# Layer-1 differential attention: softmax-ratio work split between VectorE and GpSimd, with tile scheduling re-staggered on all four engines

A Trainium2 kernel in raw Bass, reviewed for correctness before it was run.

## The reference

~~~python
import math
import jax
import jax.numpy as jnp
from jax import lax
import numpy as np
D_MODEL = 1024
BATCH = 1
SEQ = 512
DEPTH = 2
GRID_W = 64
CTX_LEN = 256
N_EVEN = (DEPTH + 1) // 2
N_ODD = DEPTH // 2
FOURIER_GROUPS = 4
FOURIER_DIM = 128
FOURIER_WIDTH = FOURIER_GROUPS * FOURIER_DIM
NA_HEADS = 8
NA_HEAD_DIM = 64
NA_WIDTH = NA_HEADS * NA_HEAD_DIM
NA_KH_MAX = 8
NA_KW = 16
AB_IN = FOURIER_WIDTH + 3 * NA_WIDTH
AB_OUT = FOURIER_WIDTH + NA_WIDTH
DIFF_HEADS = 8
DIFF_HEAD_DIM = 64
DIFF_V_DIM = 2 * DIFF_HEAD_DIM
DIFF_QK_WIDTH = DIFF_HEADS * 2 * DIFF_HEAD_DIM
DIFF_V_WIDTH = DIFF_HEADS * DIFF_V_DIM
ROPE_THETA = 10000.0
Q_BLOCK = 128
MLP_HIDDEN = 4 * D_MODEL
NORM_EPS = 1e-6
SUBLN_EPS = 1e-5
NEG_INF = -1e30
kernel_name = 'hybrid_fourier_natten_diffattn_dit'
def rms_norm(x, g, eps=NORM_EPS):
    xf = x.astype(jnp.float32)
    y = xf * lax.rsqrt(jnp.mean(xf * xf, axis=-1, keepdims=True) + eps)
    return (y * g.astype(jnp.float32)).astype(x.dtype)
def modulate(x, g, shift, scale):
    return rms_norm(x, g) * (1.0 + scale) + shift
def squared_relu_mlp(h, w_in, w_out):
    return jnp.square(jax.nn.relu(h @ w_in)) @ w_out
def to_heads(t, n_heads):
    b, l, _ = t.shape
    return t.reshape(b, l, n_heads, -1).transpose(0, 2, 1, 3)
def dense_attention(q, k, v):
    s = jnp.einsum('bhqd,bhkd->bhqk', q, k).astype(jnp.float32) * (q.shape[-1] ** -0.5)
    p = jax.nn.softmax(s, axis=-1).astype(v.dtype)
    return jnp.einsum('bhqk,bhkd->bhqd', p, v)
def fourier_mix(f):
    b, l, _ = f.shape
    z = f.reshape(b, l, FOURIER_GROUPS, FOURIER_DIM).astype(jnp.float32)
    y = jnp.fft.fft2(z, axes=(1, 3), norm='ortho').real
    return y.reshape(b, l, FOURIER_WIDTH).astype(f.dtype)
def neighbourhood_attention(q, k, v, kc, vc, rpb):
    b, n, _ = q.shape
    h, d, w = NA_HEADS, NA_HEAD_DIM, GRID_W
    rows_n = n // w
    kh = min(NA_KH_MAX, rows_n)
    def grid(t):
        return t.reshape(b, rows_n, w, h, d).transpose(0, 3, 1, 2, 4)
    qg = grid(q) * (d ** -0.5)
    kg, vg = grid(k), grid(v)
    kch, vch = to_heads(kc, h), to_heads(vc, h)
    r = jnp.arange(rows_n)
    col = jnp.arange(w)
    row_start = jnp.clip(r - kh // 2, 0, rows_n - kh)
    key_rows = row_start[:, None] + jnp.arange(kh)
    k_win = kg[:, :, key_rows]
    v_win = vg[:, :, key_rows]
    col_start = jnp.clip(col - NA_KW // 2, 0, w - NA_KW)
    in_win = (col[None, :] >= col_start[:, None]) & (col[None, :] < col_start[:, None] + NA_KW)
    dr = key_rows - r[:, None] + (NA_KH_MAX - 1)
    dc = jnp.clip(col[None, :] - col[:, None], -(NA_KW - 1), NA_KW - 1) + (NA_KW - 1)
    bias = rpb[:, dr[:, None, :, None], dc[None, :, None, :]].astype(jnp.float32)
    s_win = jnp.einsum('bhrqd,bhrjkd->bhrqjk', qg, k_win).astype(jnp.float32) + bias
    s_win = jnp.where(in_win[:, None, :], s_win, NEG_INF)
    s_ctx = jnp.einsum('bhrqd,bhkd->bhrqk', qg, kch).astype(jnp.float32)
    s = jnp.concatenate([s_win.reshape(b, h, rows_n, w, kh * w), s_ctx], axis=-1)
    p = jax.nn.softmax(s, axis=-1).astype(v.dtype)
    p_win = p[..., :kh * w].reshape(b, h, rows_n, w, kh, w)
    p_ctx = p[..., kh * w:]
    o = (jnp.einsum('bhrqjk,bhrjkd->bhrqd', p_win, v_win)
         + jnp.einsum('bhrqk,bhkd->bhrqd', p_ctx, vch))
    return o.transpose(0, 2, 3, 1, 4).reshape(b, n, NA_WIDTH)
def fourier_na_mixer(hl, hc, w_in, w_out, rpb, with_ctx_out):
    splits = [FOURIER_WIDTH, FOURIER_WIDTH + NA_WIDTH, FOURIER_WIDTH + 2 * NA_WIDTH]
    fl, ql, kl, vl = jnp.split(hl @ w_in, splits, axis=-1)
    fc, qc, kc, vc = jnp.split(hc @ w_in, splits, axis=-1)
    yl = jnp.concatenate([fourier_mix(fl), neighbourhood_attention(ql, kl, vl, kc, vc, rpb)], axis=-1) @ w_out
    if not with_ctx_out:
        return yl, None
    oc = dense_attention(to_heads(qc, NA_HEADS), to_heads(kc, NA_HEADS), to_heads(vc, NA_HEADS))
    oc = oc.transpose(0, 2, 1, 3).reshape(hc.shape[0], hc.shape[1], NA_WIDTH)
    yc = jnp.concatenate([fourier_mix(fc), oc], axis=-1) @ w_out
    return yl, yc
def axial_rope(t, rows, cols):
    half = t.shape[-1] // 2
    nf = half // 2
    inv_freq = ROPE_THETA ** (-jnp.arange(nf, dtype=jnp.float32) / nf)
    def rotate(u, pos):
        ang = pos.astype(jnp.float32)[:, None] * inv_freq
        cos = jnp.cos(ang)[:, None, None, :]
        sin = jnp.sin(ang)[:, None, None, :]
        u = u.astype(jnp.float32)
        u1, u2 = u[..., :nf], u[..., nf:]
        return jnp.concatenate([u1 * cos - u2 * sin, u1 * sin + u2 * cos], axis=-1)
    out = jnp.concatenate([rotate(t[..., :half], rows), rotate(t[..., half:], cols)], axis=-1)
    return out.astype(t.dtype)
def diff_attn_core(q, k, v, lam):
    s = jnp.einsum('bhiqd,bhikd->bhiqk', q, k).astype(jnp.float32) * (q.shape[-1] ** -0.5)
    p = jax.nn.softmax(s, axis=-1)
    a = (p[:, :, 0] - lam * p[:, :, 1]).astype(v.dtype)
    return jnp.einsum('bhqk,bhkd->bhqd', a, v)
def diff_attention_mixer(hl, hc, w_qkv, w_out, lq1, lk1, lq2, lk2, subln_g, lam_init, rows, cols, with_ctx_out):
    h, d, dv = DIFF_HEADS, DIFF_HEAD_DIM, DIFF_V_DIM
    def project(x_):
        b_, l_, _ = x_.shape
        q, k, v = jnp.split(x_ @ w_qkv, [DIFF_QK_WIDTH, 2 * DIFF_QK_WIDTH], axis=-1)
        return q.reshape(b_, l_, h, 2, d), k.reshape(b_, l_, h, 2, d), v.reshape(b_, l_, h, dv)
    ql, kl, vl = project(hl)
    qc, kc, vc = project(hc)
    ql, kl = axial_rope(ql, rows, cols), axial_rope(kl, rows, cols)
    lam = (jnp.exp(jnp.sum((lq1 * lk1).astype(jnp.float32)))
           - jnp.exp(jnp.sum((lq2 * lk2).astype(jnp.float32))) + lam_init)
    kc_h = kc.transpose(0, 2, 3, 1, 4)
    vc_h = vc.transpose(0, 2, 1, 3)
    k_all = jnp.concatenate([kc_h, kl.transpose(0, 2, 3, 1, 4)], axis=3)
    v_all = jnp.concatenate([vc_h, vl.transpose(0, 2, 1, 3)], axis=2)
    b, n = hl.shape[0], hl.shape[1]
    nb = n // Q_BLOCK
    q_blocks = ql.reshape(b, nb, Q_BLOCK, h, 2, d).transpose(1, 0, 3, 4, 2, 5)
    ol = lax.map(lambda qb: diff_attn_core(qb, k_all, v_all, lam), q_blocks)
    ol = ol.transpose(1, 0, 3, 2, 4).reshape(b, n, h, dv)
    def head_out(o):
        o = rms_norm(o, subln_g, SUBLN_EPS) * (1.0 - lam_init)
        return o.reshape(o.shape[0], o.shape[1], DIFF_V_WIDTH) @ w_out
    yl = head_out(ol)
    if not with_ctx_out:
        return yl, None
    oc = diff_attn_core(qc.transpose(0, 2, 3, 1, 4), kc_h, vc_h, lam).transpose(0, 2, 1, 3)
    return yl, head_out(oc)
def setup_inputs(seed: int = 0) -> dict:
    key = jax.random.key(seed)
    ks = jax.random.split(key, 22)
    D = D_MODEL
    def nrm(k, shape, scale):
        return jax.random.normal(k, shape, jnp.float32) * scale
    return {
        'x': nrm(ks[0], (BATCH, SEQ, D), 1.0),
        'c': nrm(ks[1], (BATCH, D), 1.0),
        'ctx': nrm(ks[2], (BATCH, CTX_LEN, D), 1.0),
        'c_ctx': nrm(ks[3], (D,), 1.0),
        'w_mod': nrm(ks[4], (DEPTH, D, 6 * D), 0.5 * D ** -0.5),
        'b_mod': nrm(ks[5], (DEPTH, 6 * D), 0.02),
        'norm_mix_g': 1.0 + nrm(ks[6], (DEPTH, D), 0.02),
        'norm_mlp_g': 1.0 + nrm(ks[7], (DEPTH, D), 0.02),
        'w_mlp_in': nrm(ks[8], (DEPTH, D, MLP_HIDDEN), D ** -0.5),
        'w_mlp_out': nrm(ks[9], (DEPTH, MLP_HIDDEN, D), MLP_HIDDEN ** -0.5),
        'w_in_ab': nrm(ks[10], (N_EVEN, D, AB_IN), D ** -0.5),
        'w_out_ab': nrm(ks[11], (N_EVEN, AB_OUT, D), AB_OUT ** -0.5),
        'na_rpb': nrm(ks[12], (N_EVEN, NA_HEADS, 2 * NA_KH_MAX - 1, 2 * NA_KW - 1), 0.1),
        'w_qkv_diff': nrm(ks[13], (N_ODD, D, 2 * DIFF_QK_WIDTH + DIFF_V_WIDTH), D ** -0.5),
        'w_out_diff': nrm(ks[14], (N_ODD, DIFF_V_WIDTH, D), DIFF_V_WIDTH ** -0.5),
        'diff_lq1': nrm(ks[15], (N_ODD, DIFF_HEAD_DIM), 0.1),
        'diff_lk1': nrm(ks[16], (N_ODD, DIFF_HEAD_DIM), 0.1),
        'diff_lq2': nrm(ks[17], (N_ODD, DIFF_HEAD_DIM), 0.1),
        'diff_lk2': nrm(ks[18], (N_ODD, DIFF_HEAD_DIM), 0.1),
        'diff_subln_g': 1.0 + nrm(ks[19], (N_ODD, DIFF_V_DIM), 0.02),
        'final_norm_g': 1.0 + nrm(ks[20], (D,), 0.02),
    }
def reference(x, c, ctx, c_ctx, w_mod, b_mod, norm_mix_g, norm_mlp_g, w_mlp_in, w_mlp_out,
              w_in_ab, w_out_ab, na_rpb, w_qkv_diff, w_out_diff, diff_lq1, diff_lk1, diff_lq2, diff_lk2,
              diff_subln_g, final_norm_g):
    n = x.shape[1]
    t = jnp.arange(n)
    rows, cols = t // GRID_W, t % GRID_W
    c_act = jax.nn.silu(c)
    cc_act = jax.nn.silu(c_ctx)
    xl, xc = x, ctx
    for i in range(DEPTH):
        last = i == DEPTH - 1
        ml = jnp.split((c_act @ w_mod[i] + b_mod[i])[:, None, :], 6, axis=-1)
        mc = jnp.split(cc_act @ w_mod[i] + b_mod[i], 6, axis=-1)
        hl = modulate(xl, norm_mix_g[i], ml[0], ml[1])
        hc = modulate(xc, norm_mix_g[i], mc[0], mc[1])
        j = i // 2
        if i % 2 == 0:
            yl, yc = fourier_na_mixer(hl, hc, w_in_ab[j], w_out_ab[j], na_rpb[j], not last)
        else:
            lam_init = 0.8 - 0.6 * math.exp(-0.3 * i)
            yl, yc = diff_attention_mixer(hl, hc, w_qkv_diff[j], w_out_diff[j], diff_lq1[j], diff_lk1[j],
                                          diff_lq2[j], diff_lk2[j], diff_subln_g[j], lam_init,
                                          rows, cols, not last)
        xl = xl + ml[2] * yl
        xl = xl + ml[5] * squared_relu_mlp(modulate(xl, norm_mlp_g[i], ml[3], ml[4]), w_mlp_in[i], w_mlp_out[i])
        if not last:
            xc = xc + mc[2] * yc
            xc = xc + mc[5] * squared_relu_mlp(modulate(xc, norm_mlp_g[i], mc[3], mc[4]), w_mlp_in[i], w_mlp_out[i])
    return rms_norm(xl, final_norm_g)
_drawn_inputs = setup_inputs
def setup_inputs(seed=0):
    import zlib
    import numpy as np
    out = dict(_drawn_inputs(seed))
    spreads = {}
    factors = {'norm_mix_g': 8.0,
     'norm_mlp_g': 4.524,
     'na_rpb': 8.0,
     'diff_lq1': 6.785,
     'diff_lk1': 8.0,
     'diff_lq2': 7.208,
     'diff_lk2': 200.0,
     'diff_subln_g': 200.0,
     'final_norm_g': 25.963}
    for name, (base, spread) in spreads.items():
        noise = np.random.default_rng([zlib.crc32(name.encode()), seed]).standard_normal(out[name].shape)
        drawn = base * np.exp(spread * noise) if base else spread * noise
        out[name] = jnp.asarray(drawn.astype(out[name].dtype))
    for name, factor in factors.items():
        out[name] = (out[name] * factor).astype(out[name].dtype)
    return out
~~~

## The kernel before

This version passed the check below.

Parts that the change does not touch are left out, as marked.

~~~python
from contextlib import ExitStack, contextmanager
import numpy as np
import concourse.bass as bass
from concourse import mybir
F32 = mybir.dt.float32
F32R = mybir.dt.float32r
ALU = mybir.AluOpType
ACT = mybir.ActivationFunctionType
AX = mybir.AxisListType
P = 128
D = 1024
KT = D // P
LAT, CTX = 512, 256
TOK = LAT + CTX
NT = TOK // P
ROWS, COLS = 8, 64
HEADS, HD = 8, 64
HID_BLOCKS = 4
EPS, SUB_EPS = 1e-6, 1e-5
LAM_INIT = 0.8 - 0.6 * float(np.exp(-0.3))
NEG = -1e30
STAGES = [("f", 4), ("q0", 4), ("k0", 4), ("dft", 5), ("v0", 4), ("out0", 8), ("mlp0", 64),
          ("k1", 8), ("q1", 8), ("v1", 8), ("out1", 8), ("mlp1", 64)]
FIRST, UNITS = {}, 0
# ... lines 25 to 27 left out
SLOTS = 4
AHEAD = 3
WINDOW = [0, 64, 192, 256]
VARIANT = [0, 1, 1, 2]
PE_MODS = 12
RING = 4
MOD_AT = {4 * j: (j, range(0, 4)) for j in range(3)}
MOD_AT |= {4 * j + 1: (j, range(4, 8)) for j in range(3)}
MOD_TURN = {4: 0, 8: 1, 12: 2}
MOD_VS = [2, 1, 1]
HPAIRS = HEADS // 2
HOLD = 12
NTILES = HPAIRS * NT
class Steps:
    def __init__(self, eng, sem):
        self.eng, self.sem, self.n = eng, sem, 0
    def wait(self, ins):
        ins.then_inc(self.sem, 1)
        self.n = self.n + 1
# ... lines 47 to 54 left out
def build(nc, t):
    ctx = ExitStack()
    with ctx:
# ... lines 58 to 187 left out
        ps = ctx.enter_context(nc.psum_tensor("ps", [P, 8, 512], F32))
        ones = ones_r[:].bitcast(F32)
        def sem(name):
            return ctx.enter_context(nc.semaphore(name))
# ... lines 192 to 251 left out
        s_made = sem("s_made")
        m_made = sem("m_made")
        e_made = sem("e_made")
        tr_made = sem("tr_made")
        th_made = sem("th_made")
        pv_made = sem("pv_made")
        ident_ok = sem("ident_ok")
        bh_made = sem("bh_made")
        bl_made = sem("bl_made")
        oh_made = sem("oh_made")
        od_made = sem("od_made")
        ol_made = sem("ol_made")
        rope_read = sem("rope_read")
        rope_done = sem("rope_done")
        kc_out = sem("kc_out")
        v1_out = sem("v1_out")
        v1_dve = sem("v1_dve")
        qh1 = sem("qh1")
        ql1 = sem("ql1")
        kh1 = sem("kh1")
        kl1 = sem("kl1")
        leps_ok = sem("leps_ok")
        s1 = sem("s1")
        first_in = sem("first_in")
        m1 = sem("m1")
        e1 = sem("e1")
        c1 = sem("c1")
        a1 = sem("a1")
        tr1 = sem("tr1")
        th1 = sem("th1")
        pv1 = sem("pv1")
        o1 = sem("o1")
        sub_sq = sem("sub_sq")
        sub_mm = sem("sub_mm")
        sub_sqrt = sem("sub_sqrt")
        sub_rec = sem("sub_rec")
        sub_bc = sem("sub_bc")
        sub_t = sem("sub_t")
        sub_hi = sem("sub_hi")
        sub_lo = sem("sub_lo")
        big_in = [[sem(f"big_in{i}{j}") for j in range(2)] for i in range(4)]
        shift_in = [sem(f"shift_in{j}") for j in range(3)]
        sqp_made = [sem(f"sqp_made{j}") for j in range(2)]
        sqp_summed = [sem(f"sqp_summed{j}") for j in range(2)]
        raw_in = [sem(f"raw_in{i}") for i in range(SLOTS)]
        mod_in = [sem(f"mod_in{i}") for i in range(RING)]
        bias_in = [sem(f"bias_in{i}") for i in range(2)]
        def mod_slot(m):
            if m < 4:
# ... lines 301 to 308 left out
        def span(g):
            return 512 if g % NT < 4 else 256
        def scores_ps(n):
            b = 3 * (n % 2)
            return ps[:, b:b + 3].rearrange("p a b -> p (a b)")
# ... lines 314 to 323 left out
        V_BANK = [0, 1, 2, 3, 6, 7]
        NORM_TOK = [TOK, TOK, TOK, LAT, LAT]
        PAIRS = LAT // 256
        def parts(n):
            return [(xl, 0, slice(0, LAT))] + ([(xc, 1, slice(LAT, TOK))] if n == TOK else [])
        ADDED = {1: 0, 2: 32, 3: 40, 4: 72}
# ... lines 330 to 338 left out
        def _(sp):
# ... lines 340 to 342 left out
            def load_half_mod(m):
                i = mod_slot(m)[0]
                for j in range(2):
                    sl = slice(4 * j, 4 * j + 4)
                    sp.dma_start(mod_w[i][:, sl], t["w_mod"][m][:, sl]).then_inc(big_in[i][j], 16)
            for m in range(4):
                if m == 3:
# ... lines 350 to 412 left out
            for u in range(FIRST["k1"], FIRST["out1"]):
                load_unit(u + SLOTS, u % SLOTS)
            sp.wait_ge(kl1, 2)
            sp.dma_start(oneh[:], t["oneh"]).then_inc(oneh_in, 16)
            sp.wait_ge(kl1, HEADS)
            sp.dma_start(selh[:], t["selh"]).then_inc(oneh_in, 16)
            for u in range(FIRST["out1"], FIRST["mlp1"]):
# ... lines 420 to 430 left out
        def _(pool):
            def low(u, s):
                pool.wait_ge(hi_made, u + 1)
                nc.gpsimd.tensor_tensor(w_lo[:, s], raw[:, s], w_hi[:, s].bitcast(F32),
                                        op=ALU.subtract).then_inc(lo_made, 1)
            def lows(first, last):
                for u in range(first + AHEAD, last + AHEAD):
                    low(u, u % SLOTS)
            def norm(i):
                pool.wait_ge(h_made, KT * i + 1)
                for k in range(1, KT):
                    pool.wait_ge(hh_made, KT * i + k + 1)
                    nc.gpsimd.tensor_tensor(h_lo[:, k, 0:NORM_TOK[i]], tmp_b[:, k % 2, 0:NORM_TOK[i]],
                                            h_hi[:, k, 0:NORM_TOK[i]].bitcast(F32),
                                            op=ALU.subtract).then_inc(h_made, 1)
            def mlp(layer):
                with pool.Fori(0, HID_BLOCKS - 1) as b:
# ... lines 448 to 457 left out
            def bias_masked(hp):
                pool.wait_ge(bias_in[hp % 2], 32 * (hp // 2 + 1))
                for i in range(2):
                    bv = bias[:, hp % 2, i].rearrange("p v (c r) -> p v c r", r=ROWS)
# ... lines 462 to 464 left out
                ins.then_inc(bias_ok, 1)
                pool.wait_ge(bias_ok, hp + 1)
            def bias_low(hp, v):
                for i in range(2):
                    pool.wait_ge(bh_made, 6 * hp + 2 * v + i + 1)
                    nc.gpsimd.tensor_tensor(bias_lo[:, hp % 2, i, v], bias[:, hp % 2, i, v], bias_hi[i][v][:].bitcast(F32),
                                            op=ALU.subtract).then_inc(bl_made, 1)
            def heads_low(hp):
                if hp == 1:
                    pool.wait_ge(unit_done, FIRST["out0"])
                pool.wait_ge(qh_made, hp + 1)
                nc.gpsimd.tensor_tensor(q_lo[hp][:], q0[:, hp], q_hi[hp][:].bitcast(F32), op=ALU.subtract).then_inc(ql_made, 1)
                pool.wait_ge(kh_made, hp + 1)
                nc.gpsimd.tensor_tensor(k_lo[hp][:], k0[:, hp], k_hi[hp][:].bitcast(F32), op=ALU.subtract).then_inc(kl_made, 1)
            def out_low(j):
                hp, sl = j // 3, slice(256 * (j % 3), 256 * (j % 3) + 256)
                pool.wait_ge(oh_made, j + 1)
                nc.gpsimd.tensor_tensor(o0_lo[:, hp, sl], o0_raw[j % 2][:], o0_hi[:, hp, sl].bitcast(F32),
                                        op=ALU.subtract).then_inc(ol_made, 1)
            heads_low(0)
            bias_masked(0)
# ... lines 486 to 494 left out
                    bias_low(hp + 1, 0)
                if hp:
                    out_low(3 * hp - 2)
                if more:
                    heads_low(hp + 1)
                    bias_low(hp + 1, 1)
                if hp:
                    out_low(3 * hp - 1)
                if more:
                    bias_low(hp + 1, 2)
            for j in range(3):
                out_low(3 * HPAIRS - 3 + j)
            lows(FIRST["out0"], FIRST["mlp0"] - 1)
            norm(1)
            lows(FIRST["mlp0"] - 1, FIRST["mlp0"])
            mlp(0)
            norm(2)
            lows(FIRST["k1"] - 1, FIRST["k1"])
            lows(FIRST["k1"], FIRST["out1"] - 1)
            pool.wait_ge(lo_made, FIRST["out1"] + AHEAD - 1)
            def keys_high1(h):
                nc.gpsimd.tensor_copy(akh[h % 2][:], k1[:, h]).then_inc(kh1, 1)
            def queries_high1(h):
                nc.gpsimd.tensor_copy(aqh[h % 2][:], q1[:, h]).then_inc(qh1, 1)
            def keys_low1(h):
                pool.wait_ge(kh1, h + 1)
                for sl in (slice(0, 384), slice(384, TOK)):
                    ins = nc.gpsimd.tensor_tensor(akl[h % 2][:, sl], k1[:, h, sl], akh[h % 2][:, sl].bitcast(F32),
                                                  op=ALU.subtract)
                ins.then_inc(kl1, 1)
            def queries_low1(h):
                pool.wait_ge(qh1, h + 1)
                for sl in (slice(0, 256), slice(256, LAT)):
                    ins = nc.gpsimd.tensor_tensor(aql[h % 2][:, sl], q1[:, h, sl], aqh[h % 2][:, sl].bitcast(F32),
                                                  op=ALU.subtract)
                ins.then_inc(ql1, 1)
            def out_square(m):
                pool.wait_ge(o1, m + 1)
                sl = slice(256 * (m % 2), 256 * (m % 2) + 256)
                ins = nc.gpsimd.tensor_tensor(osq[m // 2][:, sl], o_raw[:, m // 2, sl], o_raw[:, m // 2, sl], op=ALU.mult)
                if m % 2:
                    ins.then_inc(sub_sq, 1)
            pool.wait_ge(unit_done, FIRST["v1"] + 6)
            pool.wait_ge(rope_done, 1)
            queries_high1(0)
            keys_low1(0)
            queries_low1(0)
            lows(FIRST["out1"] - 1, FIRST["out1"])
            pool.wait_ge(lo_made, FIRST["out1"] + AHEAD)
            for h in range(HEADS):
                if h + 1 < HEADS:
                    if h:
                        pool.wait_ge(s1, 8 * h)
                        keys_high1(h + 1)
                    queries_high1(h + 1)
                    keys_low1(h + 1)
                    queries_low1(h + 1)
                if h:
                    out_square(2 * h - 2)
                    out_square(2 * h - 1)
            lows(FIRST["out1"], FIRST["mlp1"] - 1)
            norm(3)
            lows(FIRST["mlp1"] - 1, FIRST["mlp1"])
            mlp(1)
        @block.scalar
        def _(act):
            def high(u, s, n):
                act.wait_ge(raw_in[s], n)
                if not isinstance(u, int) or u >= SLOTS:
                    act.wait_ge(unit_done, u - (SLOTS - 1))
                nc.scalar.activation(w_hi[:, s], raw[:, s], ACT.Copy).then_inc(hi_made, 1)
            def high_u(u):
                high(u, u % SLOTS, 16 * (u // SLOTS + 1))
            def high_b(u, b):
                high(u + 16 * b, u % SLOTS, 64 * b + 16 * (u // SLOTS + 1))
            def squares(i, m):
                if i:
                    act.wait_ge(x_added, ADDED[i] + m + 1)
                if m >= 2:
                    act.wait_ge(sq_summed, 6 * i + m - 1)
                elif i:
                    act.wait_ge(sqp_summed[1], 2 * i)
                for x, _, cols in parts(NORM_TOK[i]):
                    ins = nc.scalar.activation(tmp_b[:, m % 2, cols], x[:, m], ACT.Square)
                ins.then_inc(sq_made, 1)
            def squares_part(i, m, j):
                x, _, cols, tok = part(i, j)
                if i and j == 0:
                    act.wait_ge(first_added, 2 * (i - 1) + m - 5)
                elif i:
                    act.wait_ge(x_added, ADDED[i] + m + 1)
                act.wait_ge(sq_summed, 6 * i + m - 1)
# ... lines 587 to 643 left out
            act.wait_ge(lam_mm, 1)
            nc.scalar.activation(lam_t[:, 2:4], ps[:, 6, 0:2], ACT.Exp).then_inc(lam_exp, 1)
            def half_rows(m):
                bank = mod_banks(m)[0]
# ... lines 648 to 717 left out
            def exps0(g, i):
# ... lines 719 to 722 left out
                nc.scalar.activation(prob0[:, c, 0:w], ps[:, c, 0:w], ACT.Exp, scale=-1.0, bias=stat[:, c:c + 1],
                                     accum_out=stat[:, 4 + c:5 + c]).then_inc(e_made, 1)
            def spread_rows(j):
                act.wait_ge(pv_made, 2 * j + 2)
# ... lines 727 to 772 left out
            for i in range(16):
                u = FIRST["k1"] + i
                high_u(u + AHEAD)
                if i < 8:
                    act.wait_ge(unit_done, u + 1)
                    nc.scalar.activation(k1[:, i, LAT:TOK], ps[:, 2 * (u % 2) + 1, 0:CTX], ACT.Copy).then_inc(kc_out, 1)
            def keys_high1(h):
                if h == 1:
                    act.wait_ge(unit_done, FIRST["out1"])
                nc.scalar.activation(akh[h % 2][:], k1[:, h], ACT.Copy).then_inc(kh1, 1)
            for j in range(2):
                for i in range(4):
                    high_u(FIRST["v1"] + 4 * j + i + AHEAD)
                if j == 0:
                    act.wait_ge(rope_done, 1)
                else:
                    act.wait_ge(unit_done, FIRST["v1"] + 6)
                    keys_high1(0)
                act.wait_ge(unit_done, FIRST["v1"] + 4 * j + 4)
                for n in range(0, NT, 1 + j):
                    nc.scalar.activation(v1[:, n, 512 * j:512 * j + 512], ps[:, V_BANK[n]], ACT.Copy).then_inc(v1_out, 1)
            def turned1(n, j):
                m = n // 2
                act.wait_ge(tr1, 2 * n + j + 1)
                if n % 2 == 0 and j == 0 and m >= 2:
                    act.wait_ge(pv1, m - 1)
                nc.scalar.activation(aturn[m % 2][:, 3 * j:3 * j + 3, P * (n % 2):P * (n % 2) + P],
                                     turn_ps.rearrange("p (c q) -> p c q", c=3), ACT.Copy).then_inc(th1, 1)
            def out_copy(m):
                act.wait_ge(pv1, m + 1)
                nc.scalar.activation(o_raw[:, m // 2, 256 * (m % 2):256 * (m % 2) + 256], out_ps,
                                     ACT.Copy).then_inc(o1, 1)
            def exps(n, i):
                act.wait_ge(m1, 2 * n + 2)
                if n >= 3 and i == 0:
                    act.wait_ge(tr1, 2 * n - 4)
                c = 16 + 2 * (n % 2) + i
                total = stat[:, 22 + n % 3:23 + n % 3] if i else l_first[:, n:n + 1]
                nc.scalar.activation(aprob[:, n % 3, i], scores_ps(n)[:, TOK * i:TOK * i + TOK], ACT.Exp, scale=-1.0,
                                     bias=stat[:, c:c + 1], accum_out=total).then_inc(e1, 1)
            N1 = 4 * HEADS
            keys_high1(1)
            for n in range(N1 + 4):
                for i in range(2):
                    if 2 <= n <= N1 + 1:
                        turned1(n - 2, i)
                    if n < N1:
                        exps(n, i)
                if n >= 5 and n % 2 == 1:
                    out_copy((n - 5) // 2)
                if n == N1 + 1:
                    act.wait_ge(sub_mm, 1)
                    nc.scalar.activation(sub_r[0:HEADS - 1, 0], ps[0:HEADS - 1, 0], ACT.Sqrt,
                                         scale=1.0 / P).then_inc(sub_sqrt, 1)
            act.wait_ge(sub_sq, HEADS - 1)
            act.wait_ge(o1, HEADS * PAIRS)
            nc.scalar.activation(osq[HEADS - 1][:], o_raw[:, HEADS - 1], ACT.Square).then_inc(sub_sq, 1)
            act.wait_ge(sub_mm, 2)
            nc.scalar.activation(sub_last[:, 0], ps[0:1, 1], ACT.Sqrt, scale=1.0 / P).then_inc(sub_sqrt, 1)
            for h in range(HEADS):
                act.wait_ge(sub_t, h + 1)
                nc.scalar.activation(o1_hi[:, h], sub_x[:, h % 2], ACT.Copy, scale=subg[:, 1:2]).then_inc(sub_hi, 1)
            for i in range(8):
                u = FIRST["out1"] + i
                if i < 7:
                    high_u(u + AHEAD)
                if i < 6:
                    squares(3, i)
            tail(3)
            norm(3)
            high_u(FIRST["mlp1"] + AHEAD - 1)
            mlp(1)
        @block.vector
        def _(dve):
            st = Steps(dve, dsteps)
            V = nc.vector
            tt = V.tensor_tensor
            def mod_step(k, target, vs):
                dve.wait_ge(mod_in[k % RING], target)
                w = mod_ring[:, k % RING]
                for v in range(vs):
                    if k == 0:
                        ins = V.tensor_scalar(mod_acc[:, v], w, cact[:, 0, v:v + 1], None, ALU.mult)
                    else:
                        dve.wait_ge(dsteps, st.n + 1 - vs)
                        ins = V.scalar_tensor_tensor(out=mod_acc[:, v], in0=w, scalar=cact[:, k, v:v + 1],
                                                     in1=mod_acc[:, v], op0=ALU.mult, op1=ALU.add)
                    ins.then_inc(dsteps, 1)
                    st.n = st.n + 1
                dve.wait_ge(dsteps, st.n)
                dve.sem_inc(mod_used, 1)
                if k == KT - 1:
                    st.wait(V.tensor_copy(acc_hi[:, 0:vs], mod_acc[:, 0:vs]))
                    tt(acc_lo[:, 0:vs], mod_acc[:, 0:vs], acc_hi[:, 0:vs].bitcast(F32), op=ALU.subtract).then_inc(mod_summed, 1)
            def extract(b, j, vs):
                m = mod_chunk(b, j)
# ... lines 869 to 871 left out
                for v in range(vs):
                    ins = tt(acc[:, v], ps[:, 4 + v].rearrange("p (c q) -> p c q", c=4), idb, op=ALU.mult)
                    ins.then_inc(dsteps, 1)
                    st.n = st.n + 1
                dve.wait_ge(dsteps, st.n)
                st.wait(V.tensor_reduce(modr[:, 0:vs], acc[:, 0:vs], AX.X, ALU.add))
                one = bass.ds(m, 1)
                for v in range(vs):
                    ins = tt(mods[:, one, v, :], modr[:, v:v + 1, :], b_mod[:, one, :], op=ALU.add)
                ins.then_inc(mod_done, 1)
            def scales(i):
                m = 12 * (i // 2) + 2 * (1 + 3 * (i % 2))
                dve.wait_ge(mod_done, m + 2 if i < 2 else 24)
                for v in range(2 if i < 3 else 1):
                    ins = V.scalar_tensor_tensor(out=gs[:, i, v].rearrange("p (a b) -> p a b", a=2),
                                                 in0=mods[:, m:m + 2, v, :], scalar=1.0,
                                                 in1=gains[:, i].rearrange("p (a b) -> p a b", a=2),
                                                 op0=ALU.add, op1=ALU.mult)
                st.wait(ins)
            def sum_squares(i, m):
                n = NORM_TOK[i]
# ... lines 893 to 905 left out
            def norm_root(i, j):
                c0, c1 = part(i, j)[3].start // P, part(i, j)[3].stop // P
                dve.wait_ge(norm_sqrt, 2 * i + j + 1)
                st.wait(V.reciprocal(stat[:, 48 + c0:48 + c1], stat[:, 40 + c0:40 + c1]))
                for c in range(c0, c1):
                    ins = V.tensor_scalar(diag[:, c], ident[:], stat[:, 48 + c:49 + c], None, ALU.mult)
                ins.then_inc(norm_diag, 1)
            def add_part(i, m, j):
# ... lines 914 to 921 left out
                V.scalar_tensor_tensor(out=x[:, m, cols], in0=ps[:, 2 * (u % 2) + j, 0:width(cols)],
                                       scalar=gate((i - 1) // 2, 2 if i % 2 else 5, v, m), in1=x[:, m, cols],
                                       op0=ALU.mult, op1=ALU.add).then_inc(x_added if j else first_added, 1)
            def tail(i):
                add_part(i, 6, 0)
# ... lines 927 to 936 left out
            def norm(i):
                n = NORM_TOK[i]
                for k in range(KT + 1):
# ... lines 940 to 953 left out
                    if k == 1:
                        dve.wait_ge(hh_made, KT * i + 1)
                        tt(h_lo[:, 0, 0:n], tmp_b[:, 0, 0:n], h_hi[:, 0, 0:n].bitcast(F32),
                           op=ALU.subtract).then_inc(h_made, 1)
            def add_x(layer, units, par, i, m, count):
                dve.wait_ge(unit_done, units)
# ... lines 960 to 965 left out
            def hidden(layer, b, i):
# ... lines 967 to 973 left out
                dve.wait_ge(relu_used, a + 1)
                st.wait(V.tensor_copy(hid_hi[:, i, 0:n], tmp_b[:, i % 2, 0:n]))
                tt(hid_lo[:, i, 0:n], tmp_b[:, i % 2, 0:n], hid_hi[:, i, 0:n].bitcast(F32),
                   op=ALU.subtract).then_inc(hid_made, 1)
            def mlp(layer):
                u0 = FIRST[f"mlp{layer}"]
# ... lines 980 to 1007 left out
            dve.sem_inc(mod_used, RING)
            st.wait(V.memset(cact_wide[:], 0.0))
            st.wait(V.memset(mod_acc[:, 0, 0:P], 1.0))
            st.wait(V.tensor_copy(ones_r[:], mod_acc[:, 0, 0:P]))
            V.memset(eps_c[:, 0:1], EPS)
            st.wait(V.memset(eps_c[:, 1:2], SUB_EPS))
            dve.sem_inc(ones_ok, 1)
            dve.wait_ge(consts_in, 16 * 7)
            lam = lam_in[:].rearrange("p (a b) -> p a b", b=2)
            tt(lam_t[0:HD, 0:2], lam[:, :, 0], lam[:, :, 1], op=ALU.mult).then_inc(lam_ok, 1)
            dve.wait_ge(exp_c, 1)
            st.wait(V.tensor_scalar(ctmp[:], ctmp[:], 1.0, None, ALU.add))
            st.wait(V.reciprocal(ctmp[:], ctmp[:]))
            st.wait(tt(cact[:], cond[:], ctmp[:], op=ALU.mult))
            V.tensor_copy(cact_wide[:, :, 0:2], cact[:]).then_inc(cact_ok, 1)
            V.tensor_reduce(group_sum[:], ident[:].rearrange("p (g v) -> p v g", g=4)[:, 0:2], AX.X, ALU.add).then_inc(group_ok, 1)
            V.tensor_scalar(subg[:, 1:2], subg[:, 0:1], 1.0 - LAM_INIT, None, ALU.mult)
            dve.wait_ge(lam_exp, 1)
            st.wait(V.scalar_tensor_tensor(out=lam_t[:, 4:5], in0=lam_t[:, 3:4], scalar=LAM_INIT,
                                           in1=lam_t[:, 2:3], op0=ALU.subtract, op1=ALU.subtract))
            def half_add(m):
# ... lines 1029 to 1044 left out
            for i in range(12):
# ... lines 1046 to 1052 left out
                if i == 4:
                    dve.wait_ge(dft_hi_s, 1)
                    tt(dft_lo[:], dft_raw[:], dft_hi[:].bitcast(F32), op=ALU.subtract).then_inc(dft_lo_s, 1)
                    dve.wait_ge(dft_lo_s, 1)
                if 4 <= i < PE_MODS:
                    half_add(i)
            for n in range(2 * NT):
                sl = slice(2 * (n % 2), 2 * (n % 2) + 2)
                dve.wait_ge(u_hi_s, n + 1)
                tt(u_lo[:, n // 2, sl].rearrange("p g c -> p (g c)"), ps[:, V_BANK[n % 6]],
                   u_hi[:, n // 2, sl].rearrange("p g c -> p (g c)").bitcast(F32), op=ALU.subtract).then_inc(u_lo_s, 1)
            scales(1)
            for g in range(4):
                dve.wait_ge(y_hi_s, g + 1)
                tt(y_lo[:, g, 0:LAT], ps[:, g], y_hi[:, g, 0:LAT].bitcast(F32), op=ALU.subtract).then_inc(y_lo_s, 1)
            for g in range(2):
                dve.wait_ge(y_hi_s, 5 + g)
                sl = slice(2 * g, 2 * g + 2)
                tt(y_lo[:, sl, LAT:TOK], ps[:, 6 + g].rearrange("p (g c) -> p g c", g=2),
                   y_hi[:, sl, LAT:TOK].bitcast(F32), op=ALU.subtract).then_inc(y_lo_s, 1)
            def least(g, i):
                dve.wait_ge(s_made, 2 * g + i + 1)
                c = 2 * (g % 2) + i
                V.tensor_reduce(stat[:, c:c + 1], ps[:, c, 0:span(g)], AX.X, ALU.min).then_inc(m_made, 1)
            def inverse(g):
                dve.wait_ge(e_made, 2 * g + 2)
                if g >= 4:
                    dve.wait_ge(pv_made, g - 3)
                c, r = 4 + 2 * (g % 2), 8 + 2 * (g % 4)
                V.reciprocal(stat[:, r:r + 2], stat[:, c:c + 2]).then_inc(r_made, 1)
            def turned(g, i):
                dve.wait_ge(tr_made, 2 * g + i + 1)
# ... lines 1085 to 1087 left out
            def out_scaled(j):
                dve.wait_ge(rows_out, j + 1)
                tt(o0_raw[j % 2][:], ps[:, 6 + j % 2, 0:256], o0_raw[j % 2][:], op=ALU.mult).then_inc(od_made, 1)
            for g in range(NTILES + 4):
                if g < NTILES:
# ... lines 1093 to 1107 left out
            norm(1)
            mlp(0)
            scales(2)
            norm(2)
            scales(3)
            dve.wait_ge(table_in, 16 * 3)
            swap = [(i + 16) % 32 for i in range(32)]
            for i in range(16):
                u = FIRST["k1"] + i
                src = ps[:, 2 * (u % 2), 0:LAT]
                dst = k1[:, i, 0:LAT] if i < 8 else q1[:, i - 8]
                f = 1.0 if i < 8 else -1.0 / 8
                dve.wait_ge(unit_done, u + 1)
                st.wait(V.stream_shuffle(rt[:, 0], src, swap))
                V.scalar_tensor_tensor(out=rt[:, 1], in0=src, scalar=f, in1=cosb[:], op0=ALU.mult,
                                       op1=ALU.mult).then_inc(rope_read, 1)
                st.wait(V.scalar_tensor_tensor(out=rt[:, 2], in0=rt[:, 0], scalar=f, in1=sinb[:], op0=ALU.mult, op1=ALU.mult))
                dve.wait_ge(rope_read, i + 1)
                st.wait(tt(dst, rt[:, 1], rt[:, 2], op=ALU.add))
            dve.sem_inc(rope_done, 1)
            dve.wait_ge(unit_done, FIRST["out1"])
            for n in range(1, NT, 2):
                V.tensor_copy(v1[:, n, 512:D], ps[:, V_BANK[n]]).then_inc(v1_dve, 1)
            def least1(n):
                for i in range(2):
                    dve.wait_ge(s1, 2 * n + 2)
                    c = 16 + 2 * (n % 2) + i
                    V.tensor_reduce(stat[:, c:c + 1], scores_ps(n)[:, TOK * i:TOK * i + TOK], AX.X, ALU.min).then_inc(m1, 1)
            def ratio(n):
                dve.wait_ge(e1, 2 * n + 2)
                c, d = 22 + n % 3, 28 + 2 * (n % 3)
                st.wait(V.reciprocal(stat[:, d:d + 1], stat[:, c:c + 1]))
                st.wait(V.tensor_scalar(stat[:, d + 1:d + 2], stat[:, d:d + 1], lam_t[:, 4:5], l_first[:, n:n + 1],
                                        ALU.mult, ALU.mult))
            def combine(n):
                d = 29 + 2 * (n % 3)
                V.scalar_tensor_tensor(out=aprob[:, n % 3, 0], in0=aprob[:, n % 3, 1], scalar=stat[:, d:d + 1],
                                       in1=aprob[:, n % 3, 0], op0=ALU.mult, op1=ALU.add).then_inc(a1, 1)
            def eps_terms(n0, n1):
                V.scalar_tensor_tensor(out=l_eps[:, n0:n1], in0=l_first[:, n0:n1], scalar=SUB_EPS * P,
                                       in1=l_first[:, n0:n1], op0=ALU.mult, op1=ALU.mult).then_inc(leps_ok, 1)
            N1 = 4 * HEADS
            least1(0)
            least1(1)
            for n in range(N1):
                ratio(n)
                combine(n)
                if n + 2 < N1:
                    least1(n + 2)
                if n == N1 - 3:
                    eps_terms(0, N1 - 4)
                if n == N1 - 1:
                    eps_terms(N1 - 4, N1)
            dve.wait_ge(sub_sqrt, 1)
            V.reciprocal(sub_r[0:HEADS - 1, 1], sub_r[0:HEADS - 1, 0]).then_inc(sub_rec, 1)
            for h in range(HEADS + 1):
                if h == 3:
                    dve.wait_ge(sub_sqrt, 2)
                    V.reciprocal(sub_last[:, 1], sub_last[:, 0]).then_inc(sub_rec, 1)
                if h < HEADS:
                    dve.wait_ge(sub_bc, h + 1)
                    if h >= 2:
                        dve.wait_ge(sub_lo, h - 1)
                    tt(sub_x[:, h % 2], o_raw[:, h], ps[:, 4 + h % 2], op=ALU.mult).then_inc(sub_t, 1)
                if h >= 1:
                    dve.wait_ge(sub_hi, h)
                    V.scalar_tensor_tensor(out=o1_lo[:, h - 1], in0=sub_x[:, (h - 1) % 2], scalar=subg[:, 1:2],
                                           in1=o1_hi[:, h - 1].bitcast(F32), op0=ALU.mult,
                                           op1=ALU.subtract).then_inc(sub_lo, 1)
            for i in range(6):
                u = FIRST["out1"] + i
                add_x(1, u + 1, u % 2, i, 2, 40 + i)
                if i:
                    sum_squares(3, i - 1)
            tail(3)
            norm(3)
# ... lines 1184 to 1192 left out
        def _(pe):
# ... lines 1194 to 1309 left out
            pe.wait_ge(lam_ok, 1)
            mm(ps[:, 6, 0:2], ones[0:HD, :], lam_t[0:HD, 0:2], start=True, stop=True).then_inc(lam_mm, 1)
            def half_mm(m):
                if m == 0:
# ... lines 1314 to 1397 left out
            def y_free(n):
                pe.wait_ge(y_lo_s, min(n + 1, 4) if n < 4 else n + 1)
            for i in range(4):
                values(FIRST["v0"] + i, i, i == 0, i == 3, y_free if i == 0 else None)
# ... lines 1402 to 1481 left out
            mlp(0)
            unit_pair(FIRST["k1"], FIRST["k1"] % SLOTS, FIRST["k1"] % 2, *h_t, both, lambda: None, h_wait(2))
            for i in range(2, 16):
                u = FIRST["k1"] + i
# ... lines 1486 to 1490 left out
            for j in range(2):
                for i in range(4):
                    values(FIRST["v1"] + 4 * j + i, i, i == 0, i == 3,
                           (lambda n: pe.wait_ge(v1_out, n + 1)) if j == 1 and i == 0 else None)
            def scores1(n):
                h, p = n // 4, n // 4 % 2
                if n % 4 == 0:
                    pe.wait_ge(ql1, h + 1)
                    pe.wait_ge(kl1, h + 1)
                if n >= 2:
                    pe.wait_ge(e1, 2 * n - 2)
# ... lines 1502 to 1522 left out
                score(1, inner[1], 0)
                score(0, outer[0], 2).then_inc(s1, 1)
                score(1, inner[1], 1)
                score(1, inner[1], 2).then_inc(s1, 1)
            def turn1(n, j):
                if j == 0:
                    pe.wait_ge(a1, n + 1)
# ... lines 1530 to 1537 left out
            def weigh1(m, j):
# ... lines 1539 to 1544 left out
                if j:
                    ins.then_inc(pv1, 1)
            def sub_sums(h):
                last = h == HEADS - 1
                pe.wait_ge(sub_sq, h + 1)
                if last:
                    mm(ps[0:1, 1], ones[:, 0:1], osq[h][:], start=True, stop=False)
                else:
                    mm(ps[0:HEADS - 1, 0], oneh[:, h, 0:HEADS - 1], osq[h][:], start=h == 0, stop=False)
                if h >= HEADS - 2:
                    pe.wait_ge(leps_ok, 2 if last else 1)
                    le = l_eps[:].rearrange("p (h t) -> p t h", t=4)
                    for t_ in range(4):
                        tok = slice(P * t_, P * t_ + P)
                        if last:
                            ins = mm(ps[0:1, 1, tok], le[:, t_, h:], ident[:], start=False, stop=t_ == 3)
                        else:
                            ins = mm(ps[0:HEADS - 1, 0, tok], le[:, t_, 0:HEADS - 1], ident[:], start=False, stop=t_ == 3)
                    ins.then_inc(sub_mm, 1)
            N1 = 4 * HEADS
            scores1(0)
            scores1(1)
            pe.wait_ge(v1_dve, 3)
            for _ in range(HOLD):
                mm(ps[:, 7].rearrange("p (c q) -> p c q", c=4), ones_r[:],
                   ones_r[:].unsqueeze(1).broadcast_to([P, 4, P]), start=True, stop=True)
            for n in range(N1 + 1):
                if n + 2 < N1:
                    scores1(n + 2)
                if n >= 1:
                    turn1(n - 1, 1)
                if n >= 3:
                    weigh1((n - 3) // 2, (n - 3) % 2)
                if n == N1 - 1:
                    pe.wait_ge(oneh_in, 32)
                    for h in range(4):
                        sub_sums(h)
                if n == N1:
                    for h in range(4, HEADS - 1):
                        sub_sums(h)
                if n < N1:
                    turn1(n, 0)
            weigh1(N1 // 2 - 1, 0)
            weigh1(N1 // 2 - 1, 1)
            sub_sums(HEADS - 1)
            pe.wait_ge(sub_rec, 1)
            def spread_head(h):
                if h >= 2:
                    pe.wait_ge(sub_t, h - 1)
                if h < HEADS - 1:
                    mm(ps[:, 4 + h % 2], selh[0:HEADS - 1, h], sub_r[0:HEADS - 1, 1], start=True, stop=True).then_inc(sub_bc, 1)
                else:
                    pe.wait_ge(sub_rec, 2)
                    mm(ps[:, 4 + h % 2], ones[0:1, :], sub_last[:, 1], start=True, stop=True).then_inc(sub_bc, 1)
            def head_wait(k):
                if k + 2 < HEADS:
                    spread_head(k + 2)
                pe.wait_ge(sub_lo, k + 1)
            spread_head(0)
            spread_head(1)
            o_t = (lambda k: o1_hi[:, k], lambda k: o1_lo[:, k])
            u = FIRST["out1"]
            unit_pair(u, u % SLOTS, u % 2, *o_t, both[:1], lambda: None, head_wait)
            for i in range(2, 6):
                u = FIRST["out1"] + i
                pe.wait_ge(x_added, 40 + i - 1)
# ... lines 1611 to 1613 left out
_OUT = (P, KT, LAT)
# ... lines 1615 to 1696 left out
def kernel(**inputs):
# ... lines 1698 to 1701 left out
    t = {k: nc.dram_tensor(k + "_dram", v.shape, mybir.dt.from_np(v.dtype), kind="ExternalInput").ap()
         for k, v in data.items()}
    t["out"] = nc.dram_tensor("out_dram", _OUT, F32, kind="ExternalOutput").ap()
# ... lines 1705 to 1711 left out
~~~

## The change

The change shortens VectorE's serial chain for each layer-1 attention tile. The two row minima become one `tensor_reduce`. The λ ratio is split into a VectorE reciprocal (`inverse1`) and a GpSimd `tensor_scalar` (`ratio`), linked by the new semaphores `inv1` and `r1`, and `combine` runs one tile later so the round trip is hidden. GpSimd's key/query splitting and output squares are spread through the tile loop so that `ratio` is never far behind. TensorE's transposes and ScalarE's evacuations are re-staggered to match.

~~~diff
--- before.py
+++ after.py
@@ -272,8 +272,10 @@
         kl1 = sem("kl1")
         leps_ok = sem("leps_ok")
         s1 = sem("s1")
         first_in = sem("first_in")
+        inv1 = sem("inv1")
+        r1 = sem("r1")
         m1 = sem("m1")
         e1 = sem("e1")
         c1 = sem("c1")
         a1 = sem("a1")
@@ -515,44 +517,60 @@
             def keys_high1(h):
                 nc.gpsimd.tensor_copy(akh[h % 2][:], k1[:, h]).then_inc(kh1, 1)
             def queries_high1(h):
                 nc.gpsimd.tensor_copy(aqh[h % 2][:], q1[:, h]).then_inc(qh1, 1)
-            def keys_low1(h):
-                pool.wait_ge(kh1, h + 1)
-                for sl in (slice(0, 384), slice(384, TOK)):
-                    ins = nc.gpsimd.tensor_tensor(akl[h % 2][:, sl], k1[:, h, sl], akh[h % 2][:, sl].bitcast(F32),
-                                                  op=ALU.subtract)
-                ins.then_inc(kl1, 1)
-            def queries_low1(h):
-                pool.wait_ge(qh1, h + 1)
-                for sl in (slice(0, 256), slice(256, LAT)):
-                    ins = nc.gpsimd.tensor_tensor(aql[h % 2][:, sl], q1[:, h, sl], aqh[h % 2][:, sl].bitcast(F32),
-                                                  op=ALU.subtract)
-                ins.then_inc(ql1, 1)
+            def keys_low1(h, piece):
+                if piece == 0:
+                    pool.wait_ge(kh1, h + 1)
+                sl = slice(384 * piece, 384 * piece + 384)
+                ins = nc.gpsimd.tensor_tensor(akl[h % 2][:, sl], k1[:, h, sl], akh[h % 2][:, sl].bitcast(F32), op=ALU.subtract)
+                if piece:
+                    ins.then_inc(kl1, 1)
+            def queries_low1(h, piece):
+                if piece == 0:
+                    pool.wait_ge(qh1, h + 1)
+                sl = slice(256 * piece, 256 * piece + 256)
+                ins = nc.gpsimd.tensor_tensor(aql[h % 2][:, sl], q1[:, h, sl], aqh[h % 2][:, sl].bitcast(F32), op=ALU.subtract)
+                if piece:
+                    ins.then_inc(ql1, 1)
             def out_square(m):
                 pool.wait_ge(o1, m + 1)
                 sl = slice(256 * (m % 2), 256 * (m % 2) + 256)
                 ins = nc.gpsimd.tensor_tensor(osq[m // 2][:, sl], o_raw[:, m // 2, sl], o_raw[:, m // 2, sl], op=ALU.mult)
                 if m % 2:
                     ins.then_inc(sub_sq, 1)
+            def ratio(n):
+                pool.wait_ge(inv1, n + 1)
+                nc.gpsimd.tensor_scalar(stat[:, 28 + n % 3:29 + n % 3], stat[:, 32 + n % 3:33 + n % 3], lam_t[:, 4:5],
+                                        l_first[:, n:n + 1], ALU.mult, ALU.mult).then_inc(r1, 1)
             pool.wait_ge(unit_done, FIRST["v1"] + 6)
             pool.wait_ge(rope_done, 1)
             queries_high1(0)
-            keys_low1(0)
-            queries_low1(0)
+            for piece in range(2):
+                keys_low1(0, piece)
+            for piece in range(2):
+                queries_low1(0, piece)
             lows(FIRST["out1"] - 1, FIRST["out1"])
             pool.wait_ge(lo_made, FIRST["out1"] + AHEAD)
-            for h in range(HEADS):
-                if h + 1 < HEADS:
-                    if h:
-                        pool.wait_ge(s1, 8 * h)
-                        keys_high1(h + 1)
-                    queries_high1(h + 1)
-                    keys_low1(h + 1)
-                    queries_low1(h + 1)
-                if h:
-                    out_square(2 * h - 2)
-                    out_square(2 * h - 1)
+            queries_high1(1)
+            for n in range(4 * HEADS):
+                ratio(n)
+                h = (n + 1) // 4 + 1
+                if h < HEADS:
+                    if n % 4 == 3:
+                        pool.wait_ge(s1, 8 * (h - 1))
+                        keys_high1(h)
+                        queries_high1(h)
+                    elif n % 4 == 0:
+                        keys_low1(h, 0)
+                        keys_low1(h, 1)
+                    elif n % 4 == 1:
+                        queries_low1(h, 0)
+                        queries_low1(h, 1)
+                if n >= 6 and n % 2 == 0:
+                    out_square(n // 2 - 3)
+            out_square(2 * HEADS - 4)
+            out_square(2 * HEADS - 3)
             lows(FIRST["out1"], FIRST["mlp1"] - 1)
             norm(3)
             lows(FIRST["mlp1"] - 1, FIRST["mlp1"])
             mlp(1)
@@ -802,9 +820,9 @@
                 act.wait_ge(pv1, m + 1)
                 nc.scalar.activation(o_raw[:, m // 2, 256 * (m % 2):256 * (m % 2) + 256], out_ps,
                                      ACT.Copy).then_inc(o1, 1)
             def exps(n, i):
-                act.wait_ge(m1, 2 * n + 2)
+                act.wait_ge(m1, n + 1)
                 if n >= 3 and i == 0:
                     act.wait_ge(tr1, 2 * n - 4)
                 c = 16 + 2 * (n % 2) + i
                 total = stat[:, 22 + n % 3:23 + n % 3] if i else l_first[:, n:n + 1]
@@ -812,16 +830,19 @@
                                      bias=stat[:, c:c + 1], accum_out=total).then_inc(e1, 1)
             N1 = 4 * HEADS
             keys_high1(1)
             for n in range(N1 + 4):
-                for i in range(2):
-                    if 2 <= n <= N1 + 1:
-                        turned1(n - 2, i)
-                    if n < N1:
-                        exps(n, i)
+                if 3 <= n <= N1 + 2:
+                    turned1(n - 3, 1)
+                if n < N1:
+                    exps(n, 0)
+                if 2 <= n <= N1 + 1:
+                    turned1(n - 2, 0)
+                if n < N1:
+                    exps(n, 1)
                 if n >= 5 and n % 2 == 1:
                     out_copy((n - 5) // 2)
-                if n == N1 + 1:
+                if n == N1 + 2:
                     act.wait_ge(sub_mm, 1)
                     nc.scalar.activation(sub_r[0:HEADS - 1, 0], ps[0:HEADS - 1, 0], ACT.Sqrt,
                                          scale=1.0 / P).then_inc(sub_sqrt, 1)
             act.wait_ge(sub_sq, HEADS - 1)
@@ -1128,36 +1149,35 @@
             dve.wait_ge(unit_done, FIRST["out1"])
             for n in range(1, NT, 2):
                 V.tensor_copy(v1[:, n, 512:D], ps[:, V_BANK[n]]).then_inc(v1_dve, 1)
             def least1(n):
-                for i in range(2):
-                    dve.wait_ge(s1, 2 * n + 2)
-                    c = 16 + 2 * (n % 2) + i
-                    V.tensor_reduce(stat[:, c:c + 1], scores_ps(n)[:, TOK * i:TOK * i + TOK], AX.X, ALU.min).then_inc(m1, 1)
-            def ratio(n):
+                dve.wait_ge(s1, 2 * n + 2)
+                c = 16 + 2 * (n % 2)
+                V.tensor_reduce(stat[:, c:c + 2], scores_ps(n).rearrange("p (i k) -> p i k", i=2), AX.X, ALU.min).then_inc(m1, 1)
+            def inverse1(n):
                 dve.wait_ge(e1, 2 * n + 2)
-                c, d = 22 + n % 3, 28 + 2 * (n % 3)
-                st.wait(V.reciprocal(stat[:, d:d + 1], stat[:, c:c + 1]))
-                st.wait(V.tensor_scalar(stat[:, d + 1:d + 2], stat[:, d:d + 1], lam_t[:, 4:5], l_first[:, n:n + 1],
-                                        ALU.mult, ALU.mult))
+                V.reciprocal(stat[:, 32 + n % 3:33 + n % 3], stat[:, 22 + n % 3:23 + n % 3]).then_inc(inv1, 1)
             def combine(n):
-                d = 29 + 2 * (n % 3)
+                dve.wait_ge(r1, n + 1)
+                d = 28 + n % 3
                 V.scalar_tensor_tensor(out=aprob[:, n % 3, 0], in0=aprob[:, n % 3, 1], scalar=stat[:, d:d + 1],
                                        in1=aprob[:, n % 3, 0], op0=ALU.mult, op1=ALU.add).then_inc(a1, 1)
             def eps_terms(n0, n1):
                 V.scalar_tensor_tensor(out=l_eps[:, n0:n1], in0=l_first[:, n0:n1], scalar=SUB_EPS * P,
                                        in1=l_first[:, n0:n1], op0=ALU.mult, op1=ALU.mult).then_inc(leps_ok, 1)
             N1 = 4 * HEADS
             least1(0)
             least1(1)
-            for n in range(N1):
-                ratio(n)
-                combine(n)
+            for n in range(N1 + 1):
+                if n < N1:
+                    inverse1(n)
+                if n:
+                    combine(n - 1)
                 if n + 2 < N1:
                     least1(n + 2)
-                if n == N1 - 3:
+                if n == N1 - 2:
                     eps_terms(0, N1 - 4)
-                if n == N1 - 1:
+                if n == N1:
                     eps_terms(N1 - 4, N1)
             dve.wait_ge(sub_sqrt, 1)
             V.reciprocal(sub_r[0:HEADS - 1, 1], sub_r[0:HEADS - 1, 0]).then_inc(sub_rec, 1)
             for h in range(HEADS + 1):
@@ -1570,21 +1590,19 @@
                    ones_r[:].unsqueeze(1).broadcast_to([P, 4, P]), start=True, stop=True)
             for n in range(N1 + 1):
                 if n + 2 < N1:
                     scores1(n + 2)
-                if n >= 1:
-                    turn1(n - 1, 1)
+                if n:
+                    turn1(n - 1, 0)
                 if n >= 3:
                     weigh1((n - 3) // 2, (n - 3) % 2)
-                if n == N1 - 1:
+                if n == N1:
                     pe.wait_ge(oneh_in, 32)
-                    for h in range(4):
+                    for h in range(HEADS - 2):
                         sub_sums(h)
-                if n == N1:
-                    for h in range(4, HEADS - 1):
-                        sub_sums(h)
-                if n < N1:
-                    turn1(n, 0)
+                if n:
+                    turn1(n - 1, 1)
+            sub_sums(HEADS - 2)
             weigh1(N1 // 2 - 1, 0)
             weigh1(N1 // 2 - 1, 1)
             sub_sums(HEADS - 1)
             pe.wait_ge(sub_rec, 1)
~~~

## The check

The check is the build for the chip, then a run in the instruction-level simulator with its race detector on. The run must end, and the outputs must be finite and agree with the reference within bounds. The ways it can end:

A. it passes
B. a data race: two accesses to the same memory (SBUF, PSUM or DRAM) that nothing orders, a PSUM bank conflict among them
C. a semaphore race: a wait that different increments can meet, or an increment or clear that is not ordered with a wait and can change what the wait sees
D. deadlock or hang: instructions wait on each other for ever, whether the build finds the cycle, the simulator stops, or the run times out
E. NaN or inf turns up in an output or on the way
F. wrong values: finite, but they differ from the reference by more than the check allows
G. a read of memory that was never written or still holds another tile's data, or an access out of bounds
H. the build refuses the kernel: no space, an operand or instruction that the hardware rules do not allow, or a check of the builder such as low-precision accumulation
I. the chip stops the program with an error

## The review, before the run

Notation: tiles n = 0..31, head n//4, pair m = n//2.

**Semaphore counts**
- `m1` now rises once per tile. `exps` waits `m1, n + 1`, which matches.
- `inv1` and `r1` each have one producer and rise 32 times. The waits are n+1.
- `tr1`/`th1` order is unchanged. ScalarE does (n,0) in trip n+2 and (n,1) at the head of trip n+3. The last is (31,1) at n=34, inside `range(N1 + 4)`.
- `out_copy(15)` runs at n=35.

**Slot reuse**
- `stat[28+n%3]`: `ratio(n)` overwrites what `combine(n-3)` read. `inverse1(n)` needs `e1 >= 2n+2`, `exps(n,0)` needs `tr1 >= 2n-4`, and that turn needed `a1 >= n-2`. Ordered.
- `stat[32+n%3]`: `combine(n-3)` already waited on `r1`, so `ratio(n-3)` has read it.
- `stat[22+n%3]` and `aprob[n%3]` are protected by the same `tr1` wait.
- Minima columns 16..19: `scores1(n)` waits for `exps(n-2)`, so `least1(n)` cannot overwrite a live bias.
- `l_first[:, n]` reaches GpSimd through `e1` then `inv1`. `lam_t[:, 4:5]` was completed by `st.wait` much earlier.

**Shapes.** `scores_ps(n)` is 1536 contiguous columns, so `i=2` gives [P,2,768] reduced to [P,2]. `tensor_scalar` with two fp32 [P,1] scalars is the same operation as before on another engine. The arithmetic is unchanged.

**Deadlock, PE trip n**
- `scores1(n+2)` needs `exps(n,1)`, which follows `turned1(n-2,0)`, transposed in PE trip n-1.
- `turn1(n-1,0)` needs `combine(n-1)`, hence `inverse1(n)` and `ratio(n-1)`. Neither needs this trip's transpose. The turn buffer needs `turned1(n-2,1)`, whose source is PE trip n-1.
- `turn1(n-1,1)` needs `turned1(n-1,0)` in ScalarE trip n+1, behind `exps(n+1,0)`. That needs `scores1(n+1)` and `turn1(n-2,1)`, both in PE trip n-1.
- Head h scores are issued in PE trip 4h-2. GpSimd finishes keys in trip 4h-4 and queries in 4h-3.
- The wait `s1, 8 * (h - 1)` is already met when `ratio(n)` returns.
- `out_square(n//2-3)` needs `out_copy` from ScalarE trip n-1, also already past.
- At the end, `sub_sums(6)` needs `out_square(13)`, hence `out_copy(13)` in ScalarE trip 31. `sub_sqrt` moved to n=34, after `turned1(31,1)`. No cycle.

**PSUM.** `sub_sums(0..5)` writes bank 0 only after `turn1(31,0)` waited on `a1 >= 32`, so every score bank has been read. Score banks are rewritten only after both exps.

**`eps_terms`.** At n=30 it reads columns 0..27. At n=32 it reads 28..31, after `e1 >= 64`. Both are ready.

**Key/query halves.** Only the second piece increments, directly behind the first on one in-order engine, as before. `queries_high1(h)` still follows the `s1` wait for head h-2.

**Least trusted place.** The squares are counted wrongly at the tail. The loop condition `n >= 6 and n % 2 == 0` runs m = 0..12, because n=30 gives 12. The tail then runs `out_square(2 * HEADS - 4)`, which is 12 again, before 13.

- m=12 is even, so the repeat adds nothing to `sub_sq`. That semaphore reaches 7 only after m=13, and ScalarE adds the eighth.
- Both executions write identical values to `osq[6][:, 0:256]`, and PE reads them only at `sub_sq >= 7`. The result is right.
- What remains is a write after write by GpSimd to the same bytes with no semaphore between. Both writes come from one FIFO engine, and each core serves the same partitions both times, so program order keeps them in order.
- The code guards same-engine reads after writes (`qh1`, `kh1`), but this repeat has no such guard. PE already overwrites bank 7 repeatedly in the `HOLD` loop without waits. A detector that demands a semaphore even here would report it.

Column 34 of `stat` is newly used. Visible neighbours are 40 and up, so no clash is seen.

Chances: A 0.60, B 0.25, C 0.02, D 0.05, E 0.01, F 0.03, G 0.02, H 0.02, I 0.00.

Forecast: A

## The result

The version failed with a data race.

~~~text
RaceCondition: Single-core race (core 0)
WRITE(osq6_157) without proper synchronization with prior op WRITE(osq6_157) which is Pool instruction #305, but this WRITE is only synchronized with Pool instructions through #303.
Prior Instruction I-1523 :  PL TensorTensor wait:S[o1]>=13 out=[dt.float32@osq6_157_set:[[512, 128], [1, 256]]] in=[dt.float32@o_raw_145_set+3072:[[4096, 128], [1, 256]], dt.float32@o_raw_145_set+3072:[[4096, 128], [1, 256]]] op=AluOpType.mult 
Current Instruction I-1527 :  PL TensorTensor wait:S[o1]>=13 out=[dt.float32@osq6_157_set:[[512, 128], [1, 256]]] in=[dt.float32@o_raw_145_set+3072:[[4096, 128], [1, 256]], dt.float32@o_raw_145_set+3072:[[4096, 128], [1, 256]]] op=AluOpType.mult 
~~~

## The repair

A later version passed the same check. Against the failing version:

~~~diff
--- before.py
+++ after.py
@@ -562,19 +562,18 @@
                         queries_high1(h)
                     elif n % 4 == 0:
                         keys_low1(h, 0)
                         keys_low1(h, 1)
                     elif n % 4 == 1:
                         queries_low1(h, 0)
                         queries_low1(h, 1)
                 if n >= 6 and n % 2 == 0:
                     out_square(n // 2 - 3)
-            out_square(2 * HEADS - 4)
             out_square(2 * HEADS - 3)
             lows(FIRST["out1"], FIRST["mlp1"] - 1)
             norm(3)
             lows(FIRST["mlp1"] - 1, FIRST["mlp1"])
             mlp(1)
         @block.scalar
         def _(act):
             def high(u, s, n):
                 act.wait_ge(raw_in[s], n)
~~~

## Why

**The fault.** One half of head 6's layer-1 squares is computed twice on GpSimd. The loop runs `for n in range(4 * HEADS)`, so n goes from 0 to 31, with

`if n >= 6 and n % 2 == 0:` / `out_square(n // 2 - 3)`

- n = 6 gives m = 0, and n = 30 gives m = 12, so the loop covers m = 0 to 12.
- The tail then calls `out_square(2 * HEADS - 4)`, which is 12 again, and `out_square(2 * HEADS - 3)`, which is 13.

For m = 12, `osq[m // 2][:, sl]` is `osq[6][:, 0:256]`, the source is `o_raw[:, 6, 0:256]`, and the wait is `o1, 13`. The tool prints the same for both instructions: `osq6_157_set` with 256 columns, source offset 3072 = 6 × 512, and `wait:S[o1]>=13`.

**Why nothing orders the two.** The second call's own wait was already met by the first, so it adds no ordering. An even m puts no increment on the instruction (`if m % 2:`), and nothing that GpSimd waits for before the second square says that the first has finished.

The message's numbers can be counted out, if each GpSimd tensor operation counts as one instruction with its wait attached, as the message prints them. From n = 27 on, `h < HEADS` is false, so trip 29 holds only `ratio(29)`. Trip 30 holds `ratio(30)` and `out_square(12)`, and trip 31 holds only `ratio(31)`. If #305 is the first `out_square(12)`, then #304 is `ratio(30)` and #303 is `ratio(29)`.

Between the two squares, `ratio(31)` waits for `inv1` 32. VectorE issues `inverse1(31)` after `combine(29)`, which waited for `r1` 30, the increment of `ratio(29)`. `combine(30)`, which waits for `ratio(30)`, comes only after `inverse1(31)`. GpSimd therefore knows of its own completions through #303, as the message says, and #305 is not covered.

**The repair.** It deletes the single line `out_square(2 * HEADS - 4)`; no other line changes. The loop still does m = 0 to 12 and the tail does 13, so each half of `osq[0]` to `osq[6]` is written once.

`sub_sq` is unaffected. It rises for m = 1, 3, 5, 7, 9, 11 and 13, seven times, and ScalarE adds the eighth. The deletion removes the surplus write itself, so it is a cure and not a silenced check.

The repaired version passed. So the split reciprocal, the merged minimum, the moved transposes and evacuations and the later `sub_sums` needed no change.

Ending the loop's squares at n = 28 and keeping the tail pair should also work (not run). An increment on the first write and a GpSimd wait for it before the second should satisfy the checker but would keep the wasted work (not run).

**Not settled.** The run stopped at this report, so no output of the failing version was compared with the reference.

## On a chip

Harm on a chip is unlikely: both instructions compute the same squares from the same `o_raw` slice, which the shown code does not rewrite in between, so either order of landing leaves the same bytes. The Trainium skill's "GPSIMD Engine Reference" says that consecutive Pool instructions are no barrier between the Q7 cores, but also that core k serves its own 16 partitions of every instruction, so here the same core repeats its own write. This rests on the code and that page; no chip run is shown.

## The review in hindsight

The review found the cause and worked it out in full: "n=30 gives 12. The tail then runs `out_square(2 * HEADS - 4)`, which is 12 again". It even wrote that a detector demanding a semaphore here would report it, then forecast A with B at 0.25.

The step that went wrong is "Both writes come from one FIFO engine, and each core serves the same partitions both times, so program order keeps them in order." That argues that the result is right. The race detector asks whether the two accesses are synchronised, and program order on GpSimd did not count for it here.

The support offered was the `HOLD` loop, where TensorE overwrites bank 7 without waits. That is a different engine, and it says nothing about how GpSimd writes are judged. The visible code had a closer hint, though also on another engine: VectorE wraps `V.memset(cact_wide[:], 0.0)` in `st.wait` before `V.tensor_copy(cact_wide[:, :, 0:2], cact[:])` rewrites part of it.

The review also did not trace what the second write is synchronised with. The wait on `o1` is the same in both calls, m = 12 carries no increment, and the wait of `ratio(31)` vouches for GpSimd work only through `ratio(29)`. Those three facts show before any run that no semaphore orders the two writes; what was left was whether the detector accepts program order.

## What to carry to other kernels

When calls are spread over the trips of another loop with a tail after it, list the exact indices that loop and tail cover together and check that each occurs once. A repeated call can leave every semaphore count and every value right and still be a write after write. In this simulator's race detector, program order on GpSimd did not order two writes to the same bytes, even of equal values, so ask which increment the second write waited for. An exemption seen on one engine need not carry over to another.
